# A change to a kernel

A Trainium2 kernel in Tile for eight cores. Each change is traced through the code before it is run; then its result is given, and at the end why.

## The inputs

From the reference program:

~~~python
D_MODEL = 1024
BATCH = 1
SEQ = 2048
DEPTH = 1
CONV_WIDTH = D_MODEL
CONV_GROUPS = 8
CONV_KERNEL = 31
SGU_WIDTH = D_MODEL
SGU_HEADS = 8
SGU_HEAD_DIM = SGU_WIDTH // SGU_HEADS
CHUNK = 128
EPS = 1e-6
OFF_A_VAL = 0
OFF_A_GLU = OFF_A_VAL + CONV_WIDTH
OFF_A_SILU = OFF_A_GLU + CONV_WIDTH
OFF_B_U = OFF_A_SILU + CONV_WIDTH
OFF_B_V = OFF_B_U + SGU_WIDTH
OFF_B_SILU = OFF_B_V + SGU_WIDTH
OFF_G_A = OFF_B_SILU + SGU_WIDTH
OFF_G_B = OFF_G_A + D_MODEL
IN_COLS = OFF_G_B + D_MODEL
kernel_name = "hybrid_conformer_conv_gmlp_adaln"
_first_inputs = setup_float32
_narrow_inputs = setup_float32
~~~

The reference program's inputs, by name, type and shape, before any split over the cores:

~~~text
x: bfloat16 [1, 2048, 1024]
c: bfloat16 [1, 1024]
w_ada: bfloat16 [1, 1024, 3072]
b_ada: bfloat16 [1, 3072]
g_pre: bfloat16 [1, 1024]
w_in: bfloat16 [1, 1024, 8192]
conv_w: bfloat16 [1, 31, 1024]
conv_b: bfloat16 [1, 1024]
conv_ln_g: bfloat16 [1, 1024]
conv_ln_b: bfloat16 [1, 1024]
w_conv_out: bfloat16 [1, 1024, 1024]
sgu_ln_g: bfloat16 [1, 1024]
sgu_ln_b: bfloat16 [1, 1024]
w_sgu: bfloat16 [1, 8, 128, 128]
b_sgu: bfloat16 [1, 8, 128]
w_sgu_out: bfloat16 [1, 1024, 1024]
w_o: bfloat16 [1, 1024, 1024]
g_final: bfloat16 [1024]
~~~

## The kernel

This version passes the check below.

~~~python
import concourse.bass as bass
from concourse import mybir
from concourse.libnrt import PhysicalAddress, get_dma_mask_from_physical, logical_to_physical_core_id
from concourse.masks import make_identity
AF = mybir.ActivationFunctionType
ALU = mybir.AluOpType
BF = mybir.dt.bfloat16
F32 = mybir.dt.float32
I32 = mybir.dt.int32
P = 128
KO = 8
T = 256
H = 32
NT = T + H
AW = 290
RW = 284
EPS = 1e-6
GROUPS = [list(range(8))]
def input_shard_spec():
    c = ("core_a", "core_b", "hbm")
    return {"w_ada": (None, None, c), "b_ada": (None, c)}
def kernel(tc, ins, outs):
    nc = tc.nc
    out = outs[0][0]
    pid = nc.sync.partition_id()
    pidv = nc.vector.partition_id()
    SYNC = mybir.DependencyInfo(mybir.DependencyClass.Sync, mybir.DependencyReason.DATA)
    def rsqrt(pool, v, name):
        shp = list(v.shape)
        yi = pool.tile(shp, I32, name=name + "_y")
        t = pool.tile(shp, F32, name=name + "_t")
        nc.vector.tensor_scalar(yi[:], v[:].bitcast(I32), 1, None, ALU.logical_shift_right)
        nc.vector.tensor_scalar(yi[:], yi[:], -1.0, float(0x5F3759DF), ALU.mult, ALU.add)
        yf = yi[:].bitcast(F32)
        for it in range(3):
            nc.vector.tensor_mul(t[:], yf, yf)
            nc.vector.scalar_tensor_tensor(out=t[:], in0=t[:], scalar=-0.5, in1=v[:], op0=ALU.mult, op1=ALU.mult)
            o = v[:] if it == 2 else yf
            nc.vector.scalar_tensor_tensor(out=o, in0=t[:], scalar=1.5, in1=yf, op0=ALU.add, op1=ALU.mult)
    with (
        tc.sbuf_pool(name="const", bufs=1) as cp,
        tc.sbuf_pool(name="work", bufs=1) as wk,
        tc.sbuf_pool(name="w", bufs=12) as wp,
        tc.tile_pool(name="dr", bufs=1, space=bass.MemoryType.DRAM) as dp,
        tc.psum_pool(name="mm", bufs=6) as pp,
        tc.psum_pool(name="sm", bufs=2) as sp,
        tc.manual_schedule(engines={mybir.EngineType.PE}),
    ):
        def after(d, other, reason="order"):
            tc.add_manual_dep(d.ins, other.ins.name, SYNC, reason=reason)
            return d
        c8 = cp.tile([KO, P], BF, name="c8")
        nc.scalar.dma_start(out=c8[:], in_=ins["c"].rearrange("a (ko p) -> (a ko) p", p=P))
        wada = cp.tile([P, KO, 384], BF, name="wada")
        wav = ins["w_ada"][0].rearrange("(ko p) n -> p ko n", p=P)
        for ks in (slice(0, 3), slice(3, 8)):
            nc.sync.dma_start(out=wada[:, ks, :], in_=wav[:, ks, :])
        x = ins["x"][0]
        xh = cp.tile([H, 1024], BF, name="xh")
        xo = cp.tile([P, 2, 1024], BF, name="xo")
        for t in range(2):
            nc.sync.dma_start(out=xo[:, t, :], in_=x[bass.ds(pid * T + t * P, P), :])
        nc.sync.dma_start(out=xh[:], in_=x[bass.ds(((pid + 7) & 7) * T + (T - H), H), :])
        bada = cp.tile([1, 384], BF, name="bada")
        nc.scalar.dma_start(out=bada[:], in_=ins["b_ada"][:, :])
        GPRE, CB, CLG, CLB = range(4)
        rows = cp.tile([32, P], BF, name="rows")
        def load_row(eng, i, nm):
            eng.dma_start(out=rows[8 * i:8 * i + 8, :], in_=ins[nm].rearrange("a (ko p) -> (a ko) p", p=P))
        load_row(nc.scalar, GPRE, "g_pre")
        w_in = ins["w_in"][0].rearrange("(ko p) n -> p ko n", p=P)
        def load_w(src, c0, dep=None):
            t = wp.tile([P, KO, 256], BF, name="wchunk")
            d = nc.sync.dma_start(out=t[:], in_=src[:, :, c0:c0 + 256])
            if dep is not None:
                after(d, dep, "gather of mod first")
            return t
        with tc.manual_schedule(engines={mybir.EngineType.DVE, mybir.EngineType.Activation}):
            warm = cp.tile([P, 512], BF, name="warm")
            nc.vector.memset(warm[:], 0.0)
            epst = cp.tile([P, 1], F32, name="epst")
            nc.vector.memset(epst[:], EPS)
            tl = cp.tile([P, 1], F32, name="tl")
            nc.scalar.activation(tl[:], epst[:], AF.Sqrt)
            ident = cp.tile([P, P], BF, name="ident")
            make_identity(nc, ident[:])
            ms = cp.tile([P, 3], F32, name="ms")
            nc.vector.memset(ms[:], 1.0)
            onec = cp.tile([P, P], BF, name="onec")
            nc.vector.memset(onec[:], 1.0)
            mtab = cp.tile([P, 8], F32, name="mtab")
            nc.vector.memset(mtab[:], 1.0)
            nc.vector.memset(mtab[:, 0:1], 0.0)
            maskh = cp.tile([P, 1], F32, name="maskh")
            nc.vector.tensor_copy(maskh[:], mtab[:, bass.ds(pidv, 1)])
            identf = cp.tile([8, 8], F32, name="identf")
            nc.vector.tensor_copy(identf[:], ident[0:8, 0:8])
            tri = cp.tile([P, P], BF, name="tri")
            nc.gpsimd.affine_select(out=tri[:], in_=onec[:], compare_op=ALU.is_ge, fill=0.0, base=0,
                                    pattern=[[1, P]], channel_multiplier=-1)
            for i, nm in ((CB, "conv_b"), (CLG, "conv_ln_g"), (CLB, "conv_ln_b")):
                load_row(nc.gpsimd, i, nm)
            cw = wk.tile([P, 1024], BF, name="cw")
            nc.gpsimd.memset(cw[:], 0.0)
            for j in range(4):
                n = 8 if j < 3 else 7
                nc.gpsimd.dma_start(out=cw[32 * j:32 * j + n, :], in_=ins["conv_w"][0][j::4, :])
            wps = sp.tile([P, 512], F32, name="wps", tag="small")
            def keep_warm(n):
                for _ in range(n):
                    nc.tensor.matmul(wps[:], lhsT=warm[:, 0:P], rhs=warm[:], start=True, stop=True)
            keep_warm(6)
            cps_ = sp.tile([P, KO], BF, name="cps_", tag="small")
            nc.tensor.transpose(cps_[:], c8[:], ident[0:8, 0:8])
            cT = cp.tile([P, KO], BF, name="cT")
            nc.vector.tensor_copy(cT[:], cps_[:])
            mps = sp.tile([1, 384], F32, name="mps", tag="small")
            for ko in range(KO):
                nc.tensor.matmul(mps[:], lhsT=cT[:, ko:ko + 1], rhs=wada[:, ko, :],
                                 start=(ko == 0), stop=(ko == KO - 1))
            mrow = cp.tile([1, 384], F32, name="mrow")
            madd = nc.vector.tensor_add(mrow[:], mps[:], bada[:])
            gpp = sp.tile([P, KO], BF, name="gpp", tag="small")
            nc.tensor.transpose(gpp[:], rows[0:8, :], ident[0:8, 0:8])
            wps = sp.tile([P, 512], F32, name="wps", tag="small")
            keep_warm(10)
            j0 = wk.tile([P, 1024], BF, name="j0", tag="T8")
            nc.scalar.activation(j0[:], xo[:, 0, :], AF.Square, accum_out=ms[:, 0:1])
            j1 = wk.tile([P, 1024], BF, name="j1", tag="T3")
            nc.vector.scalar_tensor_tensor(out=j1[:], in0=xo[:, 1, :], scalar=1.0, in1=xo[:, 1, :],
                                           op0=ALU.mult, op1=ALU.mult, accum_out=ms[:, 1:2])
            gpre = cp.tile([P, KO], F32, name="gpre")
            nc.vector.tensor_copy(gpre[:], gpp[:])
            jh = wk.tile([H, 1024], BF, name="jh", tag="T9")
            nc.scalar.activation(jh[:], xh[:], AF.Square, accum_out=ms[0:H, 2:3])
            std = cp.tile([P, 3], F32, name="std")
            nc.scalar.activation(std[:], ms[:], AF.Sqrt, bias=epst[:], scale=1.0 / 1024.0)
            rstd = cp.tile([P, 3], F32, name="rstd")
            nc.vector.reciprocal(rstd[:], std[:])
            xn = wk.tile([P, 2, 1024], BF, name="xn", tag="T1")
            xhn = wk.tile([H, 1024], BF, name="xhn", tag="T4")
            for q in range(2):
                qs = slice(512 * q, 512 * q + 512)
                nc.vector.tensor_scalar(xn[:, 0, qs], xo[:, 0, qs], rstd[:, 0:1], None, ALU.mult)
                nc.scalar.activation(xn[:, 1, qs], xo[:, 1, qs], AF.Identity, scale=rstd[:, 1:2])
                nc.vector.tensor_scalar(xhn[:, qs], xh[:, qs], rstd[0:H, 2:3], None, ALU.mult)
            mall = cp.tile([8, 384], F32, name="mall")
            tp = [pp.tile([P, 3, NT], BF, name=f"tp{q}", tag="mm") for q in range(3)]
            tps = [tp[ko // 3][:, ko % 3, :] for ko in range(KO)]
            def x_transposes(kos):
                for ko in kos:
                    ks = slice(ko * P, (ko + 1) * P)
                    for t in range(2):
                        nc.tensor.transpose(tps[ko][:, H + t * P:H + (t + 1) * P], xn[:, t, ks], ident[:])
            x_transposes(range(KO))
            for ko in range(KO):
                nc.tensor.transpose(tps[ko][:, 0:H], xhn[:, ko * P:(ko + 1) * P], ident[0:H, 0:H])
        with tc.collective(replica_groups=GROUPS, shared_outs=[mall[:]], sems=1) as cc:
            (recv,) = cc.sems
            inc = cc.remote_dma_broadcast_einops(mall[:], mrow[:], remote_sem=recv, repeat="R p f -> S (R p) f")
            cc.wait_inc(recv, inc, acquire=[mall[:]])
        modp = sp.tile([P, 24], F32, name="modp", tag="small")
        for m in range(3):
            nc.tensor.transpose(modp[:, m::3], mall[:, m * P:(m + 1) * P], identf[:])
        keep_warm(1)
        shift = cp.tile([P, KO], F32, name="shift")
        nc.scalar.copy(shift[:], modp[:, 0:8])
        sc = cp.tile([P, KO], F32, name="sc")
        nc.vector.scalar_tensor_tensor(out=sc[:], in0=modp[:, 8:16], scalar=1.0, in1=gpre[:],
                                       op0=ALU.add, op1=ALU.mult)
        hT = cp.tile([P, KO, NT], BF, name="hT")
        for ko in range(KO):
            if ko not in (1, 3, 6):
                hlast = nc.vector.tensor_scalar(hT[:, ko, :], tps[ko], sc[:, ko:ko + 1], shift[:, ko:ko + 1],
                                                ALU.mult, ALU.add)
            else:
                nc.scalar.activation(hT[:, ko, :], tps[ko], AF.Identity, bias=shift[:, ko:ko + 1],
                                     scale=sc[:, ko:ko + 1])
        tg = cp.tile([P, 1], F32, name="tg")
        nc.scalar.activation(tg[:], hT[:, 6, 0:1], AF.Gelu)
        WT = wk.tile([P, 32, 32], BF, name="WT")
        after(nc.vector.transpose(WT[:].rearrange("p b m -> p (b m)"), cw[:]), hlast)
        E = cp.tile([P, 32], BF, name="E")
        after(nc.vector.tensor_add(E[:], ident[:, 0:32], ident[:, 32:64]), hlast)
        nc.vector.tensor_add(E[:], E[:], ident[:, 64:96])
        nc.vector.tensor_add(E[:], E[:], ident[:, 96:128])
        pair = {}
        for n in (64, 32):
            pair[n] = cp.tile([P, P], F32, name=f"pair{n}")
            for j in range(P // n):
                if n == 64:
                    after(nc.vector.tensor_add(pair[n][:, 64 * j:64 * j + 64], ident[:, 0:64], ident[:, 64:128]), hlast)
                else:
                    nc.vector.tensor_copy(pair[n][:, 32 * j:32 * j + 32], E[:])
        nc.vector.tensor_scalar(E[:], E[:], 0.5, None, ALU.mult)
        Rt = []
        tanhs = []
        for hf in range(2):
            a = wk.tile([P, 4, AW], BF, name="a", bufs=2)
            nc.gpsimd.memset(a[:, :, NT:AW], 0.0)
            for q in range(2):
                wg = load_w(w_in, 1024 + 512 * hf + 256 * q, madd if hf or q else None)
                wv = load_w(w_in, 512 * hf + 256 * q, madd)
                pss = [pp.tile([P, NT], F32, name=f"gv{k}", tag="mm") for k in range(4)]
                order = [(k, ko) for k in range(4) for ko in range(KO)]
                if not (hf or q):
                    order.sort(key=lambda o: (o[0] == 3, o[1], o[0]))
                for k, ko in order:
                    i, w = k // 2, (wg, wv)[k % 2]
                    nc.tensor.matmul(pss[k][:], lhsT=w[:, ko, i * P:(i + 1) * P], rhs=hT[:, ko, :],
                                     start=(ko == 0), stop=(ko == KO - 1))
                for i in range(2):
                    g = 2 * q + i
                    gp, vp = pss[2 * i:2 * i + 2]
                    th = wk.tile([P, NT], F32, name="th", bufs=2)
                    tanhs.append(nc.scalar.activation(th[:], gp[:], AF.Tanh, scale=0.5))
                    nc.vector.scalar_tensor_tensor(out=a[:, g, 0:NT], in0=th[:], scalar=1.0, in1=vp[:],
                                                   op0=ALU.add, op1=ALU.mult)
            nc.vector.tensor_scalar(a[:, :, 0:H], a[:, :, 0:H], maskh[:], None, ALU.mult)
            ad = dp.tile([512, AW], BF, name=f"ad{hf}")
            nc.gpsimd.dma_start(out=ad[:].rearrange("(g c) u -> c g u", c=P), in_=a[:])
            R = wk.tile([P, 16, RW], BF, name=f"R{hf}", tag=f"E{1 + hf}")
            for j in range(4):
                nc.gpsimd.dma_start(out=R[32 * j:32 * j + 32, :, :],
                                    in_=ad[:].rearrange("(b c) u -> c b u", c=32)[:, :, 2 + j:2 + j + RW])
            Rt.append(R)
        wsg = wk.tile([P, 8, P], BF, name="wsg")
        after(nc.gpsimd.dma_start(out=wsg[:], in_=ins["w_sgu"][0].rearrange("h t s -> t h s")), tanhs[1])
        bsr = wk.tile([1, 8, P], BF, name="bsr")
        after(nc.gpsimd.dma_start(out=bsr[:], in_=ins["b_sgu"][:, :, :]), tanhs[1])
        slg = wk.tile([P, 1024], BF, name="slg")
        slb = wk.tile([P, 1024], BF, name="slb")
        after(nc.gpsimd.dma_start(out=slg[:], in_=ins["sgu_ln_g"][0, :].partition_broadcast(P)), tanhs[1])
        after(nc.gpsimd.dma_start(out=slb[:], in_=ins["sgu_ln_b"][0, :].partition_broadcast(P)), tanhs[1])
        gfin = {}
        for n in (64, 32):
            gfin[n] = cp.tile([P, 8 * n], BF, name=f"gfin{n}")
            for j in range(P // n):
                after(nc.gpsimd.dma_start(out=gfin[n][n * j:n * j + n, :],
                                          in_=ins["g_final"][8 * n * j:8 * n * j + 8 * n].partition_broadcast(n)),
                      tanhs[7])
        vps = sp.tile([P, 32], BF, name="vps", tag="small")
        nc.tensor.transpose(vps[:], rows[:], ident[0:32, 0:32])
        vec = cp.tile([P, 4, KO], F32, name="vec")
        nc.vector.tensor_copy(vec[:].rearrange("p v k -> p (v k)"), vps[:])
        gv = wk.tile([P, 2, 1024], BF, name="gv", tag="T9")
        st = wk.tile([P, 2, 2, 6], F32, name="st")
        for hf in range(2):
            wv = [load_w(w_in, 4096 + 512 * hf + 256 * q) for q in range(2)]
            for t in range(2):
                vp = pp.tile([P, 512], F32, name="vp2", tag="mm")
                for q in range(2):
                    for ko in range(KO):
                        nc.tensor.matmul(vp[:, 256 * q:256 * q + 256], lhsT=hT[:, ko, H + t * P:H + (t + 1) * P],
                                         rhs=wv[q][:, ko, :], start=(ko == 0), stop=(ko == KO - 1))
                nc.scalar.activation(gv[:, t, 512 * hf:512 * (hf + 1)], vp[:], AF.Gelu)
                nc.vector.bn_stats(st[:, t, hf, :], gv[:, t, 512 * hf:512 * (hf + 1)])
        wsT = wk.tile([P, 8, P], BF, name="wsT")
        for hh in range(2):
            tp = sp.tile([P, 4, P], BF, name="wtp", tag="small")
            for i in range(4):
                nc.tensor.transpose(tp[:, i, :], wsg[:, hh * 4 + i, :], ident[:])
            nc.vector.tensor_mul(wsT[:, hh * 4:hh * 4 + 4, :], tp[:], tri[:].unsqueeze(1).broadcast_to([P, 4, P]))
        mv = wk.tile([P, 2, 2], F32, name="mv")
        vn = wk.tile([P, 2, 1024], BF, name="vn", tag="T7")
        for t in range(2):
            nc.vector.bn_aggr(mv[:, t, :], st[:, t, :, :].rearrange("p a b -> p (a b)"))
        rv = wk.tile([P, 2], F32, name="rv")
        nc.vector.tensor_scalar(rv[:], mv[:, :, 1], EPS, None, ALU.add)
        rsqrt(wk, rv, "rv")
        for t in range(2):
            nc.vector.tensor_scalar(vn[:, t, :], gv[:, t, :], mv[:, t, 0:1], rv[:, t:t + 1],
                                    ALU.subtract, ALU.mult)
            nc.vector.tensor_mul(vn[:, t, :], vn[:, t, :], slg[:])
            nc.vector.tensor_add(vn[:, t, :], vn[:, t, :], slb[:])
        def proj(c0, func, dst, scale=1.0, part=range(4)):
            for q in part:
                w = load_w(w_in, c0 + 256 * q)
                ps = pp.tile([P, 2, T], F32, name="ps", tag="mm")
                for i in range(2):
                    cs = slice(i * P, (i + 1) * P)
                    for ko in range(KO):
                        nc.tensor.matmul(ps[:, i, :], lhsT=w[:, ko, cs], rhs=hT[:, ko, H:NT],
                                         start=(ko == 0), stop=(ko == KO - 1))
                act = nc.scalar.activation(dst[:, 2 * q:2 * q + 2, :], ps[:], func, scale=scale)
            return act
        gu = wk.tile([P, KO, T], BF, name="gu", tag="T3")
        proj(3072, AF.Gelu, gu)
        mallb = cp.tile([8, 384], BF, name="mallb")
        nc.vector.tensor_copy(mallb[:], mall[:])
        gate = cp.tile([P, 1024], BF, name="gate")
        for hf in range(2):
            gp = pp.tile([P, 512], F32, name="gtp", tag="mm")
            for R_, c0, n, o in (((5, 128, 256, 0), (6, 0, 256, 256)), ((6, 256, 128, 0), (7, 0, 384, 128)))[hf]:
                nc.tensor.matmul(gp[:, o:o + n], lhsT=ident[0:8, R_:R_ + 1].broadcast_to([8, P]),
                                 rhs=mallb[:, c0:c0 + n], start=True, stop=True)
            nc.vector.tensor_scalar(gate[:, 512 * hf:512 * hf + 512], gp[:], 0.5, None, ALU.mult)
        sz = wk.tile([P, KO, T], BF, name="sz", tag="T4")
        proj(5120, AF.Silu, sz, part=(0, 1))
        sg = wk.tile([P, KO, T], BF, name="sg", tag="T5")
        YB = wk.tile([P, KO, T], BF, name="YB")
        for h in range(8):
            s_ps = pp.tile([P, 2, P], F32, name="sps", tag="mm")
            for t in range(2):
                nc.tensor.matmul(s_ps[:, t, :], lhsT=vn[:, t, h * P:(h + 1) * P], rhs=wsT[:, h, :],
                                 start=True, stop=False)
                nc.tensor.matmul(s_ps[:, t, :], lhsT=onec[0:1, :], rhs=bsr[0:1, h, :], start=False, stop=True)
            nc.vector.tensor_mul(sg[:, h, :], s_ps[:].rearrange("p a b -> p (a b)"), gu[:, h, :])
        proj(5120, AF.Silu, sz, part=(2, 3))
        for q in range(4):
            nc.vector.tensor_mul(YB[:, 2 * q:2 * q + 2, :], sg[:, 2 * q:2 * q + 2, :], sz[:, 2 * q:2 * q + 2, :])
        Wd = wk.tile([P, 32, 8, 32], BF, name="Wd", tag="E0")
        for q in range(16):
            bs = slice(2 * q, 2 * q + 2)
            eng = nc.gpsimd if q % 8 < 3 else nc.vector
            eng.tensor_tensor(Wd[:, bs, :, :], WT[:, bs, 0:8].unsqueeze(3).broadcast_to([P, 2, 8, 32]),
                              E[:].unsqueeze(1).unsqueeze(1).broadcast_to([P, 2, 8, 32]), ALU.mult)
        y = wk.tile([P, KO, T], BF, name="y", tag="T1")
        ysq = wk.tile([P, KO, T], BF, name="ysq", tag="T8")
        ydone = []
        for g in range(KO):
            cps = pp.tile([P, T], F32, name="cps", tag="mm")
            R = Rt[g // 4]
            for m in range(8):
                for i in range(4):
                    nc.tensor.matmul(cps[32 * i:32 * i + 32, :], lhsT=Wd[:, 4 * g + i, m, :],
                                     rhs=R[:, (4 * g + i) % 16, 4 * m:4 * m + T],
                                     start=(m == 0), stop=(m == 7), tile_position=(0, 32 * i))
            ydone.append(nc.vector.tensor_scalar(y[:, g, :], cps[:], vec[:, CB, g:g + 1], None, ALU.add))
            nc.scalar.activation(ysq[:, g, :], cps[:], AF.Square, bias=vec[:, CB, g:g + 1])
        wo = wk.tile([P, KO, 1024], BF, name="wo")
        wov = ins["w_o"][0].rearrange("(ko p) n -> p ko n", p=P)
        for j in range(4):
            after(nc.gpsimd.dma_start(out=wo[:, :, 256 * j:256 * j + 256], in_=wov[:, :, 256 * j:256 * j + 256]),
                  ydone[2 * j])
        for j in range(4):
            cs = slice(256 * j, 256 * j + 256)
            nc.gpsimd.tensor_tensor(wo[:, :, cs], wo[:, :, cs], gate[:, cs].unsqueeze(1).broadcast_to([P, KO, 256]),
                                    ALU.mult)
        sza = wk.tile([P, KO, T], BF, name="sza", tag="T4")
        proj(2048, AF.Silu, sza)
        stp = sp.tile([P, 2, 2], F32, name="stp", tag="small")
        for t in range(2):
            for k, src in enumerate((y, ysq)):
                for g in range(KO):
                    nc.tensor.matmul(stp[:, t, k:k + 1], lhsT=src[:, g, t * P:(t + 1) * P], rhs=onec[:, 0:1],
                                     start=(g == 0), stop=(g == KO - 1))
        sts = wk.tile([P, 2, 2], F32, name="sts")
        nc.vector.tensor_scalar(sts[:], stp[:], 1.0 / 1024.0, None, ALU.mult)
        var = wk.tile([P, 2], F32, name="var")
        nc.vector.tensor_mul(var[:], sts[:, :, 0], sts[:, :, 0])
        nc.vector.tensor_sub(var[:], sts[:, :, 1], var[:])
        nc.vector.tensor_scalar(var[:], var[:], 0.0, EPS, ALU.max, ALU.add)
        rsqrt(wk, var, "var")
        dg = wk.tile([P, 2, 2, P], BF, name="dg")
        for t in range(2):
            nc.vector.tensor_scalar(dg[:, 0, t, :], ident[:], sts[:, t, 0:1], None, ALU.mult)
            nc.vector.tensor_scalar(dg[:, 1, t, :], ident[:], var[:, t:t + 1], None, ALU.mult)
        sB = wk.tile([P, KO, T], BF, name="sB", tag="T5")
        sA = wk.tile([P, KO, T], BF, name="sA", tag="T3")
        proj(7168, AF.Tanh, sB, 0.5, (0, 1))
        bps = sp.tile([P, 2, T], F32, name="bps", tag="small")
        for k in range(2):
            nc.tensor.matmul(bps[:, k, :], lhsT=onec[:], rhs=dg[:, k, :, :].rearrange("p t c -> p (t c)"),
                             start=True, stop=True)
        proj(7168, AF.Tanh, sB, 0.5, (2, 3))
        bst = wk.tile([P, 2, T], BF, name="bst")
        nc.vector.tensor_copy(bst[:], bps[:])
        YA = wk.tile([P, KO, T], BF, name="YA", tag="T7")
        yc = wk.tile([P, KO, T], BF, name="yc", tag="T8")
        yd = wk.tile([P, KO, T], BF, name="yd", tag="T9")
        for q in range(4):
            gs = slice(2 * q, 2 * q + 2)
            nc.vector.tensor_sub(yc[:, gs, :], y[:, gs, :], bst[:, 0:1, :].broadcast_to([P, 2, T]))
            nc.vector.tensor_mul(yc[:, gs, :], yc[:, gs, :], bst[:, 1:2, :].broadcast_to([P, 2, T]))
            for g in (2 * q, 2 * q + 1):
                nc.scalar.activation(yd[:, g, :], yc[:, g, :], AF.Silu, bias=vec[:, CLB, g:g + 1],
                                     scale=vec[:, CLG, g:g + 1])
            nc.vector.tensor_mul(YA[:, gs, :], yd[:, gs, :], sza[:, gs, :])
        ga = proj(6144, AF.Tanh, sA, 0.5)
        after(nc.scalar.activation(tl[:], sA[:, 7, 0:1], AF.Sqrt, scale=0.0, bias=epst[:]), ga)
        wcv = ins["w_conv_out"][0].rearrange("(ko p) n -> p ko n", p=P)
        wsv = ins["w_sgu_out"][0].rearrange("(ko p) n -> p ko n", p=P)
        wsl = [load_w(wsv, 256 * q) for q in range(4)]
        wcl = [load_w(wcv, 256 * q) for q in range(4)]
        waves = [(0, 64), (64, 64), (128, 64), (192, 32), (224, 32)]
        mBs, mTs, fps, sss = {}, {}, {}, {}
        def out_proj(w, wl, Y, halves):
            r0, n = waves[w]
            for hf in range(halves):
                m = KO // halves
                ps = pp.tile([P, m, n], F32, name="ops", tag="mm")
                for i in range(m):
                    o = hf * m + i
                    for ko in range(KO):
                        nc.tensor.matmul(ps[:, i, :], lhsT=wl[o // 2][:, ko, (o % 2) * P:(o % 2) * P + P],
                                         rhs=Y[:, ko, r0:r0 + n], start=(ko == 0), stop=(ko == KO - 1))
                yield hf * m, m, ps
        def stage_B(w):
            r0, n = waves[w]
            mB = wk.tile([P, KO, n], BF, name=f"mB{n}", bufs=2)
            for o, m, ps in out_proj(w, wsl, YB, 1):
                nc.vector.scalar_tensor_tensor(out=mB[:], in0=sB[:, :, r0:r0 + n],
                                               scalar=1.0, in1=ps[:], op0=ALU.add, op1=ALU.mult)
            mBs[w] = mB
        def stage_A(w):
            r0, n = waves[w]
            mT = wk.tile([P, KO, n], BF, name=f"mT{n}", bufs=2)
            for o, m, ps in out_proj(w, wcl, YA, 2):
                mA = wk.tile([P, m, n], BF, name=f"mA{n}", bufs=2)
                nc.vector.scalar_tensor_tensor(out=mA[:], in0=sA[:, o:o + m, r0:r0 + n],
                                               scalar=1.0, in1=ps[:], op0=ALU.add, op1=ALU.mult)
                nc.vector.tensor_add(mT[:, o:o + m, :], mA[:], mBs[w][:, o:o + m, :])
            mTs[w] = mT
        def stage_O(w):
            r0, n = waves[w]
            t, ro0 = divmod(r0, P)
            c = 8 * n
            ps = pp.tile([P, c], F32, name="fps", tag="mm")
            for k in range(KO + 1):
                ko = KO if k == 0 else k - 1
                for j in range(P // n):
                    cs = slice(c * j, c * j + c)
                    lt = ident[:, ro0:ro0 + n] if ko == KO else mTs[w][:, ko, :]
                    rh = xo[:, t, cs] if ko == KO else wo[:, ko, cs]
                    nc.tensor.matmul(ps[n * j:n * j + n, :], lhsT=lt, rhs=rh, start=(k == 0),
                                     stop=(k == KO), tile_position=(0, n * j))
            jk = wk.tile([P, c], BF, name=f"jk{n}")
            ss = wk.tile([P, 1], F32, name="ss", bufs=2)
            nc.scalar.activation(jk[:], ps[:], AF.Square, accum_out=ss[:])
            fps[w], sss[w] = ps, ss
        def stage_P(w):
            r0, n = waves[w]
            c, J = 8 * n, P // n
            ro = wk.tile([P, c], BF, name=f"ro{w}")
            sps = sp.tile([P, 1], F32, name="sps2", tag="small")
            nc.tensor.matmul(sps[:], lhsT=pair[n][:], rhs=sss[w][:], start=True, stop=True)
            sd = wk.tile([P, 1], F32, name="sd", bufs=2)
            nc.scalar.activation(sd[:], sps[:], AF.Sqrt, bias=epst[:], scale=1.0 / 1024.0)
            nc.vector.reciprocal(sd[:], sd[:])
            nc.vector.scalar_tensor_tensor(out=ro[:], in0=fps[w][:], scalar=sd[:], in1=gfin[n][:],
                                           op0=ALU.mult, op1=ALU.mult)
            o_view = out.rearrange("(s r) (j c) -> j r s c", s=8, j=J)[:, r0:r0 + n]
            every = wk.tile([P, 8, c], BF, name=f"every{w}", tag=f"E{w}")
            with tc.collective(replica_groups=GROUPS, shared_outs=[every[:]], sems=1, stream=f"wave{w}") as cc:
                (recv,) = cc.sems
                for arm in tc.SwitchCoreId([mybir.EngineType.Pool, mybir.EngineType.SP], n=256):
                    rank = arm.logical % 8
                    phys = [logical_to_physical_core_id(arm.logical - rank + r, arm.node_id_4, trn_type="TRN2")
                            for r in range(8)]
                    if rank:
                        to = PhysicalAddress.from_phys(phys[0], node_id=arm.node_id_4)
                        cc.remote_dma(every[:, rank, :], ro[:], remote_sem=recv, pid=to.pnc,
                                      routing_id=to.rid,
                                      dma_engine_mask=get_dma_mask_from_physical(phys[rank], phys[0]))
                    else:
                        k = sum(bin(get_dma_mask_from_physical(phys[r], phys[0])).count("1") for r in range(1, 8))
                        for j in range(J):
                            nc.sync.dma_start(out=o_view[j, :, 0, :], in_=ro[n * j:n * j + n, :])
                        cc.wait_entry_barrier(synchronizes=[every[:]])
                        cc.wait_inc(recv, k, acquire=[every[:]])
                        for j in range(J):
                            eng = nc.sync if j % 2 else nc.gpsimd
                            eng.dma_start(out=o_view[j, :, 1:8, :], in_=every[n * j:n * j + n, 1:8, :])
        stage_B(0)
        stage_A(0)
        for w in range(1, len(waves)):
            stage_B(w)
            stage_O(w - 1)
            stage_A(w)
            stage_P(w - 1)
        stage_O(len(waves) - 1)
        stage_P(len(waves) - 1)
~~~

## The check

Each version is built for the chip and then run in the instruction-level simulator with its race detector on. The run must end, and the outputs must be finite and agree with the reference within bounds. A version can fail by a data race, a semaphore race, a deadlock, NaN or inf, wrong values, a read of memory that it has not written, or a refusal by the build. The simulator fills memory that was never written with NaN and refuses most reads of bytes that still belong to an earlier tile. Tile gives a tile its slot at its first write; tiles of one tag take their slots in the order in which the code first writes them, while other ready work may be reordered; a deadlock over slots is found when the kernel is built.

## Change 1, to the kernel above

~~~diff
--- before.py
+++ after.py
@@ -56,11 +56,12 @@
         for ks in (slice(0, 3), slice(3, 8)):
             nc.sync.dma_start(out=wada[:, ks, :], in_=wav[:, ks, :])
         x = ins["x"][0]
-        xh = cp.tile([H, 1024], BF, name="xh")
+        xh = cp.tile([P, 256], BF, name="xh")
         xo = cp.tile([P, 2, 1024], BF, name="xo")
         for t in range(2):
             nc.sync.dma_start(out=xo[:, t, :], in_=x[bass.ds(pid * T + t * P, P), :])
-        nc.sync.dma_start(out=xh[:], in_=x[bass.ds(((pid + 7) & 7) * T + (T - H), H), :])
+        xhv = x[bass.ds(((pid + 7) & 7) * T + (T - H), H), :].rearrange("r (q c) -> q r c", q=4)
+        nc.sync.dma_start(out=xh[:], in_=xhv)
         bada = cp.tile([1, 384], BF, name="bada")
         nc.scalar.dma_start(out=bada[:], in_=ins["b_ada"][:, :])
         GPRE, CB, CLG, CLB = range(4)
@@ -84,7 +85,7 @@
             nc.scalar.activation(tl[:], epst[:], AF.Sqrt)
             ident = cp.tile([P, P], BF, name="ident")
             make_identity(nc, ident[:])
-            ms = cp.tile([P, 3], F32, name="ms")
+            ms = cp.tile([P, 4], F32, name="ms")
             nc.vector.memset(ms[:], 1.0)
             onec = cp.tile([P, P], BF, name="onec")
             nc.vector.memset(onec[:], 1.0)
@@ -98,6 +99,13 @@
             tri = cp.tile([P, P], BF, name="tri")
             nc.gpsimd.affine_select(out=tri[:], in_=onec[:], compare_op=ALU.is_ge, fill=0.0, base=0,
                                     pattern=[[1, P]], channel_multiplier=-1)
+            E = cp.tile([P, 32], BF, name="E")
+            nc.vector.tensor_add(E[:], ident[:, 0:32], ident[:, 32:64])
+            nc.vector.tensor_add(E[:], E[:], ident[:, 64:96])
+            nc.vector.tensor_add(E[:], E[:], ident[:, 96:128])
+            pair = {n: cp.tile([P, P], F32, name=f"pair{n}") for n in (64, 32)}
+            nc.vector.tensor_copy(pair[32][:].rearrange("p (j r) -> p j r", r=32),
+                                  E[:].unsqueeze(1).broadcast_to([P, 4, 32]))
             for i, nm in ((CB, "conv_b"), (CLG, "conv_ln_g"), (CLB, "conv_ln_b")):
                 load_row(nc.gpsimd, i, nm)
             cw = wk.tile([P, 1024], BF, name="cw")
@@ -105,7 +113,7 @@
             for j in range(4):
                 n = 8 if j < 3 else 7
                 nc.gpsimd.dma_start(out=cw[32 * j:32 * j + n, :], in_=ins["conv_w"][0][j::4, :])
-            wps = sp.tile([P, 512], F32, name="wps", tag="small")
+            wps = pp.tile([P, 512], F32, name="wps", tag="mm")
             def keep_warm(n):
                 for _ in range(n):
                     nc.tensor.matmul(wps[:], lhsT=warm[:, 0:P], rhs=warm[:], start=True, stop=True)
@@ -122,39 +130,48 @@
             madd = nc.vector.tensor_add(mrow[:], mps[:], bada[:])
             gpp = sp.tile([P, KO], BF, name="gpp", tag="small")
             nc.tensor.transpose(gpp[:], rows[0:8, :], ident[0:8, 0:8])
-            wps = sp.tile([P, 512], F32, name="wps", tag="small")
+            wps = pp.tile([P, 512], F32, name="wps", tag="mm")
             keep_warm(10)
             j0 = wk.tile([P, 1024], BF, name="j0", tag="T8")
             nc.scalar.activation(j0[:], xo[:, 0, :], AF.Square, accum_out=ms[:, 0:1])
+            CU = 704
             j1 = wk.tile([P, 1024], BF, name="j1", tag="T3")
-            nc.vector.scalar_tensor_tensor(out=j1[:], in0=xo[:, 1, :], scalar=1.0, in1=xo[:, 1, :],
+            nc.vector.scalar_tensor_tensor(out=j1[:, 0:CU], in0=xo[:, 1, 0:CU], scalar=1.0, in1=xo[:, 1, 0:CU],
                                            op0=ALU.mult, op1=ALU.mult, accum_out=ms[:, 1:2])
-            gpre = cp.tile([P, KO], F32, name="gpre")
-            nc.vector.tensor_copy(gpre[:], gpp[:])
-            jh = wk.tile([H, 1024], BF, name="jh", tag="T9")
-            nc.scalar.activation(jh[:], xh[:], AF.Square, accum_out=ms[0:H, 2:3])
+            jh = wk.tile([P, 256], BF, name="jh", tag="T9")
+            nc.scalar.activation(jh[:], xh[:], AF.Square, accum_out=ms[:, 3:4])
+            nc.scalar.activation(j1[:, CU:1024], xo[:, 1, CU:1024], AF.Square, accum_out=ms[:, 2:3])
+            hps = sp.tile([P, 1], F32, name="hps", tag="small")
+            nc.tensor.matmul(hps[:], lhsT=pair[32][:], rhs=ms[:, 3:4], start=True, stop=True)
+            nc.vector.tensor_add(ms[:, 1:2], ms[:, 1:2], ms[:, 2:3])
+            nc.vector.tensor_copy(ms[:, 2:3], hps[:])
             std = cp.tile([P, 3], F32, name="std")
-            nc.scalar.activation(std[:], ms[:], AF.Sqrt, bias=epst[:], scale=1.0 / 1024.0)
+            nc.scalar.activation(std[:], ms[:, 0:3], AF.Sqrt, bias=epst[:], scale=1.0 / 1024.0)
             rstd = cp.tile([P, 3], F32, name="rstd")
             nc.vector.reciprocal(rstd[:], std[:])
             xn = wk.tile([P, 2, 1024], BF, name="xn", tag="T1")
-            xhn = wk.tile([H, 1024], BF, name="xhn", tag="T4")
-            for q in range(2):
-                qs = slice(512 * q, 512 * q + 512)
-                nc.vector.tensor_scalar(xn[:, 0, qs], xo[:, 0, qs], rstd[:, 0:1], None, ALU.mult)
-                nc.scalar.activation(xn[:, 1, qs], xo[:, 1, qs], AF.Identity, scale=rstd[:, 1:2])
-                nc.vector.tensor_scalar(xhn[:, qs], xh[:, qs], rstd[0:H, 2:3], None, ALU.mult)
+            xhn = wk.tile([P, 256], BF, name="xhn", tag="T4")
+            gpre = cp.tile([P, KO], F32, name="gpre")
+            nc.scalar.activation(xn[:, 1, 512:1024], xo[:, 1, 512:1024], AF.Identity, scale=rstd[:, 1:2])
+            nc.vector.tensor_scalar(xn[:, 0, 0:512], xo[:, 0, 0:512], rstd[:, 0:1], None, ALU.mult)
+            nc.vector.tensor_scalar(xn[:, 1, 0:512], xo[:, 1, 0:512], rstd[:, 1:2], None, ALU.mult)
+            nc.vector.tensor_scalar(xhn[:], xh[:], rstd[:, 2:3], None, ALU.mult)
+            nc.vector.tensor_scalar(xn[:, 0, 512:1024], xo[:, 0, 512:1024], rstd[:, 0:1], None, ALU.mult)
+            nc.vector.tensor_copy(gpre[:], gpp[:])
             mall = cp.tile([8, 384], F32, name="mall")
             tp = [pp.tile([P, 3, NT], BF, name=f"tp{q}", tag="mm") for q in range(3)]
             tps = [tp[ko // 3][:, ko % 3, :] for ko in range(KO)]
             def x_transposes(kos):
                 for ko in kos:
-                    ks = slice(ko * P, (ko + 1) * P)
                     for t in range(2):
-                        nc.tensor.transpose(tps[ko][:, H + t * P:H + (t + 1) * P], xn[:, t, ks], ident[:])
-            x_transposes(range(KO))
+                        nc.tensor.transpose(tps[ko][:, H + t * P:H + (t + 1) * P], xn[:, t, ko * P:(ko + 1) * P],
+                                            ident[:])
+            x_transposes(range(4))
             for ko in range(KO):
-                nc.tensor.transpose(tps[ko][:, 0:H], xhn[:, ko * P:(ko + 1) * P], ident[0:H, 0:H])
+                q, b = divmod(ko, 2)
+                qs = slice(32 * q, 32 * q + 32)
+                nc.tensor.transpose(tps[ko][:, 0:H], xhn[:, b * P:(b + 1) * P], ident[:, qs])
+            x_transposes(range(4, KO))
         with tc.collective(replica_groups=GROUPS, shared_outs=[mall[:]], sems=1) as cc:
             (recv,) = cc.sems
             inc = cc.remote_dma_broadcast_einops(mall[:], mrow[:], remote_sem=recv, repeat="R p f -> S (R p) f")
@@ -169,30 +186,21 @@
         nc.vector.scalar_tensor_tensor(out=sc[:], in0=modp[:, 8:16], scalar=1.0, in1=gpre[:],
                                        op0=ALU.add, op1=ALU.mult)
         hT = cp.tile([P, KO, NT], BF, name="hT")
-        for ko in range(KO):
-            if ko not in (1, 3, 6):
-                hlast = nc.vector.tensor_scalar(hT[:, ko, :], tps[ko], sc[:, ko:ko + 1], shift[:, ko:ko + 1],
-                                                ALU.mult, ALU.add)
-            else:
-                nc.scalar.activation(hT[:, ko, :], tps[ko], AF.Identity, bias=shift[:, ko:ko + 1],
-                                     scale=sc[:, ko:ko + 1])
+        with tc.manual_schedule(engines={mybir.EngineType.DVE, mybir.EngineType.Activation}):
+            for ko in range(KO):
+                if ko not in (1, 4, 6):
+                    hlast = nc.vector.tensor_scalar(hT[:, ko, :], tps[ko], sc[:, ko:ko + 1], shift[:, ko:ko + 1],
+                                                    ALU.mult, ALU.add)
+                else:
+                    nc.scalar.activation(hT[:, ko, :], tps[ko], AF.Identity, bias=shift[:, ko:ko + 1],
+                                         scale=sc[:, ko:ko + 1])
         tg = cp.tile([P, 1], F32, name="tg")
         nc.scalar.activation(tg[:], hT[:, 6, 0:1], AF.Gelu)
         WT = wk.tile([P, 32, 32], BF, name="WT")
         after(nc.vector.transpose(WT[:].rearrange("p b m -> p (b m)"), cw[:]), hlast)
-        E = cp.tile([P, 32], BF, name="E")
-        after(nc.vector.tensor_add(E[:], ident[:, 0:32], ident[:, 32:64]), hlast)
-        nc.vector.tensor_add(E[:], E[:], ident[:, 64:96])
-        nc.vector.tensor_add(E[:], E[:], ident[:, 96:128])
-        pair = {}
-        for n in (64, 32):
-            pair[n] = cp.tile([P, P], F32, name=f"pair{n}")
-            for j in range(P // n):
-                if n == 64:
-                    after(nc.vector.tensor_add(pair[n][:, 64 * j:64 * j + 64], ident[:, 0:64], ident[:, 64:128]), hlast)
-                else:
-                    nc.vector.tensor_copy(pair[n][:, 32 * j:32 * j + 32], E[:])
-        nc.vector.tensor_scalar(E[:], E[:], 0.5, None, ALU.mult)
+        after(nc.vector.tensor_scalar(E[:], E[:], 0.5, None, ALU.mult), hlast)
+        for j in range(2):
+            after(nc.vector.tensor_add(pair[64][:, 64 * j:64 * j + 64], ident[:, 0:64], ident[:, 64:128]), hlast)
         Rt = []
         tanhs = []
         for hf in range(2):
@@ -226,8 +234,9 @@
             Rt.append(R)
         wsg = wk.tile([P, 8, P], BF, name="wsg")
         after(nc.gpsimd.dma_start(out=wsg[:], in_=ins["w_sgu"][0].rearrange("h t s -> t h s")), tanhs[1])
-        bsr = wk.tile([1, 8, P], BF, name="bsr")
-        after(nc.gpsimd.dma_start(out=bsr[:], in_=ins["b_sgu"][:, :, :]), tanhs[1])
+        bsr = wk.tile([P, 8, P], BF, name="bsr")
+        after(nc.gpsimd.dma_start(out=bsr[:].rearrange("p h t -> p (h t)"),
+                                  in_=ins["b_sgu"][0].rearrange("h t -> (h t)").partition_broadcast(P)), tanhs[1])
         slg = wk.tile([P, 1024], BF, name="slg")
         slb = wk.tile([P, 1024], BF, name="slb")
         after(nc.gpsimd.dma_start(out=slg[:], in_=ins["sgu_ln_g"][0, :].partition_broadcast(P)), tanhs[1])
@@ -303,9 +312,10 @@
             s_ps = pp.tile([P, 2, P], F32, name="sps", tag="mm")
             for t in range(2):
                 nc.tensor.matmul(s_ps[:, t, :], lhsT=vn[:, t, h * P:(h + 1) * P], rhs=wsT[:, h, :],
-                                 start=True, stop=False)
-                nc.tensor.matmul(s_ps[:, t, :], lhsT=onec[0:1, :], rhs=bsr[0:1, h, :], start=False, stop=True)
-            nc.vector.tensor_mul(sg[:, h, :], s_ps[:].rearrange("p a b -> p (a b)"), gu[:, h, :])
+                                 start=True, stop=True)
+            nc.vector.tensor_add(sg[:, h, :].rearrange("p (a b) -> p a b", a=2), s_ps[:],
+                                 bsr[:, h:h + 1, :].broadcast_to([P, 2, P]))
+            nc.vector.tensor_mul(sg[:, h, :], sg[:, h, :], gu[:, h, :])
         proj(5120, AF.Silu, sz, part=(2, 3))
         for q in range(4):
             nc.vector.tensor_mul(YB[:, 2 * q:2 * q + 2, :], sg[:, 2 * q:2 * q + 2, :], sz[:, 2 * q:2 * q + 2, :])
@@ -383,10 +393,11 @@
         wsv = ins["w_sgu_out"][0].rearrange("(ko p) n -> p ko n", p=P)
         wsl = [load_w(wsv, 256 * q) for q in range(4)]
         wcl = [load_w(wcv, 256 * q) for q in range(4)]
+        groups = [(0, 64), (64, 64), (128, 64), (192, 64)]
         waves = [(0, 64), (64, 64), (128, 64), (192, 32), (224, 32)]
         mBs, mTs, fps, sss = {}, {}, {}, {}
         def out_proj(w, wl, Y, halves):
-            r0, n = waves[w]
+            r0, n = groups[w]
             for hf in range(halves):
                 m = KO // halves
                 ps = pp.tile([P, m, n], F32, name="ops", tag="mm")
@@ -397,14 +408,14 @@
                                          rhs=Y[:, ko, r0:r0 + n], start=(ko == 0), stop=(ko == KO - 1))
                 yield hf * m, m, ps
         def stage_B(w):
-            r0, n = waves[w]
+            r0, n = groups[w]
             mB = wk.tile([P, KO, n], BF, name=f"mB{n}", bufs=2)
             for o, m, ps in out_proj(w, wsl, YB, 1):
                 nc.vector.scalar_tensor_tensor(out=mB[:], in0=sB[:, :, r0:r0 + n],
                                                scalar=1.0, in1=ps[:], op0=ALU.add, op1=ALU.mult)
             mBs[w] = mB
         def stage_A(w):
-            r0, n = waves[w]
+            r0, n = groups[w]
             mT = wk.tile([P, KO, n], BF, name=f"mT{n}", bufs=2)
             for o, m, ps in out_proj(w, wcl, YA, 2):
                 mA = wk.tile([P, m, n], BF, name=f"mA{n}", bufs=2)
@@ -421,7 +432,7 @@
                 ko = KO if k == 0 else k - 1
                 for j in range(P // n):
                     cs = slice(c * j, c * j + c)
-                    lt = ident[:, ro0:ro0 + n] if ko == KO else mTs[w][:, ko, :]
+                    lt = ident[:, ro0:ro0 + n] if ko == KO else mTs[r0 // 64][:, ko, r0 % 64:r0 % 64 + n]
                     rh = xo[:, t, cs] if ko == KO else wo[:, ko, cs]
                     nc.tensor.matmul(ps[n * j:n * j + n, :], lhsT=lt, rhs=rh, start=(k == 0),
                                      stop=(k == KO), tile_position=(0, n * j))
@@ -464,10 +475,12 @@
                             eng.dma_start(out=o_view[j, :, 1:8, :], in_=every[n * j:n * j + n, 1:8, :])
         stage_B(0)
         stage_A(0)
-        for w in range(1, len(waves)):
+        for w in range(1, 4):
             stage_B(w)
             stage_O(w - 1)
             stage_A(w)
             stage_P(w - 1)
-        stage_O(len(waves) - 1)
-        stage_P(len(waves) - 1)
+        stage_O(3)
+        stage_O(4)
+        stage_P(3)
+        stage_P(4)
~~~

### Trace

**Step 1. Hunks in order.**
- `xh` becomes [128,256]; source view `xhv` is [4,32,256], on the sync queue.
- `ms` gains column 3.
- `E` and `pair[32]` are built early on DVE; `pair[64]` is only named there.
- Both `wps` tiles move from tag "small" (2 slots) to "mm" (6 slots).
- Statistics: `j1` is split at 704, `jh` is [128,256], `hps` is new in "small", `gpre` moves later, `xhn` is [128,256].
- Halo transposes use `ident[:, qs]`; x transposes are split 4 + 4.
- The hT loop gets manual order, with ACT taking 1, 4, 6.
- `E` is halved after `hlast`; `pair[64]` is filled there.
- `bsr` is broadcast to 128 partitions; the bias matmul becomes a DVE add.
- `groups` (4 of 64) drive B and A; `waves` (5) still drive O and P; the tail order changes.

**Step 2. Halo load.** `xhv` has q stride 256, r stride 1024, c stride 1. In order (q, r, c) it holds 4·32·256 = 32768 elements, as many as `xh`. Does partition 32q+r receive row r, columns 256q to 256q+255? Walked in order, yes. The SBUF side steps partitions in dim 0 only, so the Trainium skill's DMA warning about later dims that step partitions does not apply. The two sides have different dims. The skill's DMA page reports completed copies whose two sides split their dims differently, but that is the chip, not this builder's shape check, so a small doubt remains. Rows start at ((pid+7)&7)·256+224, which is at most 2016, so the last row is 2047: in bounds.

**Step 3. E and pair[32].** `E[p,r]` sums four ident slices, giving 1 where p mod 32 = r. The copy repeats it over four column blocks, so `pair32[k,m]` = 1 when k≡m mod 32. `make_identity` precedes it in code, and `ident` is a tracked tile. Could halving `E` corrupt `pair[32]`? The copy is complete before a tracked overwrite of `E`, and `pair[32]` is its own tile. `Wd` reads `E` after the halving, as needed. `pair[64]` is written in both 64-column halves before `stage_P(0)` reads it.

**Step 4. Sums of squares.** The ACT order is j0→ms0, jh→ms3, j1 tail→ms2, std. DVE does the j1 head→ms1, `ms1 += ms2`, then `ms2 = hps`, then the reciprocal. Is column 2 overwritten while it is still needed? The add reads it first on DVE and the copy follows; the tracked write-after-read orders them. Columns 0:704 and 704:1024 cover all 1024. `hps[m]` adds `ms3` at the four partitions sharing m mod 32, which are the four quarters of halo row m mod 32. All 128 partitions of `rstd[:,2:3]` are therefore valid for the `xhn` scale. Every `ms` byte read has been written.

A cycle? PE's hps needs jh (ACT) and pair32 (DVE, early). DVE's copy needs hps. ACT's std needs that copy. ACT's jh and j1 tail come before std and need only loads and the early DVE memset of `ms`. The chain runs one way.

**Step 5. "small" slots.** First writes are: cps_ slot 0, mps 1, gpp 0 after the cT copy, hps 1 after `madd`, modp 1 after the hps copy, vps 0 after `gpre`. DVE runs cT and `madd` before j1, so hps gets its slot. `gpre` now follows the xn work; its DVE predecessors wait on hps and rstd, both earlier than modp on PE. No cycle appears. `gpre` is still written before `sc`.

**Step 6. "mm" slots.** wps first 0, wps second 1, tp0 2, tp1 3, tp2 4, gv0 5, gv1 0, gv2 1, gv3 2. `keep_warm(1)` after modp uses the second wps through the rebound name, before the gv matmuls on PE, so slot 1 frees before gv2. Slot 0 frees after the first six matmuls. gv3 waits for tp0's readers, which are the hT operations. With transposes 0–3 first, tp0 and tp1 are first written, then tp2 by halo ko=6: order kept. Each wps is 2 KiB, one bank; tp is 3·288·2 = 1728 bytes.

**Step 7. Halo transposes.** For ko=0: q=0, b=0, `ident[:,0:32]`. For ko=3: q=1, b=1, columns 32:64, data columns 128:256, which are original 384:512. For ko=7: q=3, b=1, columns 96:128. The skill gives a transpose as in.T @ identity, so out[c,r] = xhn[32q+r, 128b+c], of shape [128,32]. Contraction is over 128 on both operands, starting at partition 0. Is a non-square selector accepted? Each output column has a single 1, so no value is mixed. The skill states no squareness rule, so a builder check on this remains possible. The skill warns that 2-byte transposes write in pairs: runs are 32 and 128 columns, starting at column offsets 0, 32 and 160 plus multiples of 288. All are even, so each pair is an aligned word. These 2-byte transposes do not accumulate, and the tp banks hold nothing else, so sharing them loses nothing here.

**Step 8. hT loop.** tp0 holds ko 0–2, read DVE, ACT, DVE; tp1 holds 3–5, read DVE, ACT, DVE; tp2 holds 6 and 7, read ACT, DVE. Could one bank collide? Tile serialises same-bank pairs of two engines, in code order, and that agrees with both manual queues. `hlast` is ko=7 on DVE.

**Step 9. Bias.** `s_ps` has channel on partitions and position on free; the old ones-row matmul added `bsr[h,pos]` to every partition. The broadcast DMA supplies 1024 values per partition to [P,1024]; the view [P,2,128] adds them to both t. DVE has one PSUM input. Each t matmul now starts and stops alone in disjoint columns, so cleared bits harm nothing. The intermediate bf16 rounding in `sg` is small. Space per partition for `bsr` is unchanged, since the allocator reserved those bytes on all partitions.

**Step 10. Groups and waves.** Group 3 covers 192–255. Wave 0 uses mTs[0] 0:64; wave 2 mTs[2]; wave 3 192//64=3, columns 0:32; wave 4 224//64=3, columns 32:64. Keys 0–3 exist. mT64 has 2 slots: A(2) needs mT0, last read by O(0); A(3) needs mT1, last read by O(1). Both readers precede on PE. `ops` for B is [128,8,64] fp32, exactly 2 KiB.

Tail: O(3), O(4), P(3), P(4) hold two fps of six mm slots. `ss` has two slots: O(4)'s replaces ss2, last read by P(2)'s matmul, earlier on PE. `jk32` is rewritten by ACT after its own earlier write. `sd` and `sps2` rotate over two. Are the waves' output rows still covered? All five go through `stage_P`, rows 0–255, with unchanged collectives and streams and `every` tags E0–E4.

**Step 11. Weighing.** No race, cycle or unwritten read has been found; index arithmetic matches at first, middle and last trips. The riskiest new access is the halo transpose with a 32-column selector, closed by `ident[:, qs]` against `xhn[:, b * P:(b + 1) * P]`. What remains is a possible builder refusal there or at the differently split DMA. The forecast is a pass.

Verdict before the run: it passes the check (chance of passing: 77 in 100).

### Result

The version passed the check.

## Why change 1 passed

A near version deadlocked:

~~~text
concourse.bass_interp.DeadlockException: Deadlock detected!
Tile hps_215 (needed by I-216, InstMatmult from kernel.py::145) is waiting for a slot of tag 'small' of pool 'sm' (bufs=2); all of that tag's slots are held by gpp_195, wps_197.
Tile wchunk_645 (needed by I-646, InstDMACopy from kernel.py::75) is waiting for a slot of tag 'wchunk' (without tag= or offset=, a tile's tag is its name) of pool 'w' (bufs=12); all of that tag's slots are held by wchunk_298, wchunk_300, wchunk_344, wchunk_346, wchunk_400, wchunk_402, wchunk_446, wchunk_448, wchunk_522, wchunk_524, wchunk_564, wchunk_566.
[cut]
~~~

From that version to this one (the hunks that bear on the fault; 2 others are left out):

~~~diff
--- before.py
+++ after.py
@@ -114,5 +114,5 @@
                 n = 8 if j < 3 else 7
                 nc.gpsimd.dma_start(out=cw[32 * j:32 * j + n, :], in_=ins["conv_w"][0][j::4, :])
-            wps = sp.tile([P, 512], F32, name="wps", tag="small")
+            wps = pp.tile([P, 512], F32, name="wps", tag="mm")
             def keep_warm(n):
                 for _ in range(n):
@@ -131,5 +131,5 @@
             gpp = sp.tile([P, KO], BF, name="gpp", tag="small")
             nc.tensor.transpose(gpp[:], rows[0:8, :], ident[0:8, 0:8])
-            wps = sp.tile([P, 512], F32, name="wps", tag="small")
+            wps = pp.tile([P, 512], F32, name="wps", tag="mm")
             keep_warm(10)
             j0 = wk.tile([P, 1024], BF, name="j0", tag="T8")
~~~

The easiest place to break was the "small" tag, which has two slots. The change adds `hps` there and moves the copy of `gpp` behind the DVE work that needs `rstd`.

In the near version `wps = sp.tile([P, 512], F32, name="wps", tag="small")` stood between `gpp` and `hps`. Its message says that `hps_215` waits while `gpp_195, wps_197` hold both slots. `gpp` is freed only after `nc.vector.tensor_copy(gpre[:], gpp[:])`. On the manually ordered DVE queue that copy follows the copy of `hps`, the reciprocal and the `xn` work. The slot of `wps` was no way out: `keep_warm(1)` after `modp` still writes that tile, and it comes later than the matmul into `hps` on the manually ordered PE queue. So `hps` needed the slot of `gpp`, and `gpp` could be read only after `hps`.

In this version `wps = pp.tile([P, 512], F32, name="wps", tag="mm")` takes both `wps` tiles out of that tag. The order is `cps_`, `mps`, `gpp`, `hps`: `hps` takes the slot of `mps`, whose reader `madd` comes earlier on DVE. The rule, that a tag's slots must free before a later first write, comes from the message and the stated check. Two other hunks between the versions are not shown, but the holders that the message names are `gpp` and `wps`. The `wchunk_645` line is likely a consequence.

The trace in hindsight. The forecast was right. Step 5 decided it: it places `hps` in the slot freed by `madd` and sees that `gpre` now follows `hps`. It did not spell out that `wps` in "small" would have closed the cycle.

Step 2 misreads the DMA page: the copies it lists with the two sides' dims split differently are among those that timed out over the descriptor limit. The forecast does not rest on that sentence. The count of slots in step 6 agrees: `wps` 0 and 1, `tp` 2 to 4, `gv` 5, 0, 1, 2.

The run settles the two doubts of steps 2 and 7 for the builder and simulator: the load with differently split dims and the transpose with `ident[:, qs]` of 32 columns are accepted and give right values. Whether the chip does the same is not run.

To carry over. When a change adds a PSUM tile to a small tag and delays the reader of an earlier tile on a manually ordered engine, list the tag's first writes in order and check that the slot the new tile is to take is freed by a last access, read or write, that does not wait on the new tile.
